# A change to a kernel

A Trainium2 kernel in Tile for eight cores. Each change is traced through the code before it is run; then its result is given, and at the end why.

## The inputs

From the reference program:

~~~python
D_MODEL = 1024
BATCH = 1
SEQ = 1024
DEPTH = 1
GRID_W = 64
CTX_LEN = 256
F_GROUPS = 4
F_GROUP_DIM = 128
F_WIDTH = F_GROUPS * F_GROUP_DIM
DN_HEADS = 8
DN_HEAD_DIM = 128
DN_WIDTH = DN_HEADS * DN_HEAD_DIM
CONV_K = 3
CHUNK = 64
N_DIR = 2
IN_SPLITS = (F_WIDTH, F_WIDTH, 3 * DN_WIDTH, DN_WIDTH, N_DIR * DN_HEADS, N_DIR * DN_HEADS, D_MODEL, D_MODEL)
IN_COLS = sum(IN_SPLITS)
IN_OFFSETS = tuple(int(o) for o in np.cumsum(IN_SPLITS)[:-1])
DEEPNORM_ALPHA = (2 * DEPTH) ** 0.25
DEEPNORM_BETA = (8 * DEPTH) ** -0.25
EPS = 1e-6
kernel_name = 'hybrid_fourier_deltanet_dit'
_drawn_inputs = setup_float32
def setup_float32(seed: int = 0) -> dict:
    key = jax.random.key(0)
    ks = jax.random.split(key, 17)
    f32 = jnp.float32
    def nrm(k, shape, scale):
        return jax.random.normal(k, shape, f32) * scale
    x = nrm(ks[0], (BATCH, SEQ, D_MODEL), 1.0)
    c = nrm(ks[1], (BATCH, D_MODEL), 1.0)
    ctx = nrm(ks[2], (BATCH, CTX_LEN, D_MODEL), 1.0)
    c_ctx = nrm(ks[3], (D_MODEL,), 1.0)
    w_mod = nrm(ks[4], (DEPTH, D_MODEL, 3 * D_MODEL), 0.5 * D_MODEL ** -0.5)
    b_mod = nrm(ks[5], (DEPTH, 3 * D_MODEL), 0.02)
    w_in = nrm(ks[6], (DEPTH, D_MODEL, IN_COLS), D_MODEL ** -0.5)
    conv_w = nrm(ks[7], (DEPTH, CONV_K, 3 * DN_WIDTH), CONV_K ** -0.5)
    a_log = jnp.log(jax.random.uniform(ks[8], (DEPTH, N_DIR, DN_HEADS), f32, 1.0, 16.0))
    dt = jnp.exp(jax.random.uniform(ks[9], (DEPTH, N_DIR, DN_HEADS), f32, math.log(1e-3), math.log(1e-1)))
    dt_bias = dt + jnp.log(-jnp.expm1(-dt))
    dn_norm_w = 1.0 + nrm(ks[10], (DEPTH, DN_HEAD_DIM), 0.02)
    w_dn_out = nrm(ks[11], (DEPTH, DN_WIDTH, D_MODEL), DEEPNORM_BETA * DN_WIDTH ** -0.5)
    w_fmix = nrm(ks[12], (DEPTH, F_GROUPS, F_GROUP_DIM, F_GROUP_DIM), F_GROUP_DIM ** -0.5)
    w_f_out = nrm(ks[13], (DEPTH, F_WIDTH, D_MODEL), DEEPNORM_BETA * F_WIDTH ** -0.5)
    w_out = nrm(ks[14], (DEPTH, D_MODEL, D_MODEL), DEEPNORM_BETA * D_MODEL ** -0.5)
    ln_g = 1.0 + nrm(ks[15], (DEPTH, D_MODEL), 0.02)
    ln_b = nrm(ks[16], (DEPTH, D_MODEL), 0.02)
    return {'x': x, 'c': c, 'ctx': ctx, 'c_ctx': c_ctx, 'w_mod': w_mod, 'b_mod': b_mod,
            'w_in': w_in, 'conv_w': conv_w, 'a_log': a_log, 'dt_bias': dt_bias,
            'dn_norm_w': dn_norm_w, 'w_dn_out': w_dn_out, 'w_fmix': w_fmix, 'w_f_out': w_f_out,
            'w_out': w_out, 'ln_g': ln_g, 'ln_b': ln_b}
def setup_float32(seed=0):
    import zlib
    import numpy as np
    out = dict(_drawn_inputs(seed))
    spreads = {}
    factors = {'ctx': 8.0,
     'c_ctx': 8.0,
     'b_mod': 8.0,
     'a_log': 8.0,
     'dt_bias': 6.395,
     'dn_norm_w': 180.849,
     'ln_g': 22.608,
     'ln_b': 23.165,
     'w_fmix': 4.782,
     'w_f_out': 4.876}
    for name, (base, spread) in spreads.items():
        noise = np.random.default_rng([zlib.crc32(name.encode()), seed]).standard_normal(out[name].shape)
        drawn = base * np.exp(spread * noise) if base else spread * noise
        out[name] = jnp.asarray(drawn.astype(out[name].dtype))
    for name, factor in factors.items():
        out[name] = (out[name] * factor).astype(out[name].dtype)
    return out
def setup_inputs():
    return {k: jnp.asarray(v).astype(jnp.bfloat16) for k, v in setup_float32(0).items()}
~~~

## The kernel

This version passes the check below.

~~~python
import numpy as np
import ml_dtypes
from concourse import bass, mybir
BF = mybir.dt.bfloat16
F32 = mybir.dt.float32
ACTF = mybir.ActivationFunctionType
ALU = mybir.AluOpType
ET = mybir.EngineType
EPS = 1e-6
ALPHA = 2.0 ** 0.25
CORES = ("core_a", "core_b", "hbm")
GROUPS = [list(range(8))]
NCH = 10
DIRS = (0, 1)
OFF_F, OFF_FG, OFF_Q, OFF_K, OFF_V, OFF_G, OFF_B, OFF_RF, OFF_RD = (
    0, 512, 1024, 2048, 3072, 4096, 5120, 5152, 6176)
def input_shard_spec():
    return {
        "x": (None, CORES, None),
        "ctx": (None, CORES, None),
        "w_mod": (None, None, CORES),
        "b_mod": (None, CORES),
        "a_log": (None, None, CORES),
        "dt_bias": (None, None, CORES),
        "w_fmix": (None, ("core_a", "core_b"), None, None),
    }
def _pos_embedding():
    rows, cols, dim = 16, 64, 1024
    quarter = dim // 4
    omega = (1.0 / (10000.0 ** (np.arange(quarter, dtype=np.float32) / quarter))).astype(np.float32)
    pr = np.arange(rows, dtype=np.float32)[:, None] * omega
    pc = np.arange(cols, dtype=np.float32)[:, None] * omega
    er = np.concatenate([np.sin(pr), np.cos(pr)], axis=-1)
    ec = np.concatenate([np.sin(pc), np.cos(pc)], axis=-1)
    pe = np.concatenate([np.broadcast_to(er[:, None, :], (rows, cols, dim // 2)),
                         np.broadcast_to(ec[None, :, :], (rows, cols, dim // 2))], axis=-1)
    return np.ascontiguousarray(pe.reshape(rows * cols, dim)).astype(ml_dtypes.bfloat16)
def _masks():
    p = np.arange(128)
    c32 = np.arange(32)
    r = p % 32
    blocks = {}
    blocks["ident"] = np.eye(128)
    blocks["ones"] = np.ones((128, 128))
    lower = (p[:, None] > p[None, :]).astype(np.float64)
    for d in DIRS:
        incl = (p[:, None] <= p[None, :]) if d == 0 else (p[:, None] >= p[None, :])
        blocks[f"U{d}"] = incl.astype(np.float64)
        blocks[f"SL{d}"] = lower if d == 0 else lower.T
        strict_t = lower.T if d == 0 else lower
        same32 = (p[:, None] // 32) == (p[None, :] // 32)
        blocks[f"BD{d}"] = strict_t * same32
        rb, cb = p[None, :] // 32, p[:, None] // 32
        if d == 0:
            off = (rb % 2 == 1) & (cb == rb - 1)
        else:
            off = (rb % 2 == 0) & (cb == rb + 1)
        blocks[f"OFF{d}"] = off.astype(np.float64)
    blocks["IC"] = (r[:, None] == c32[None, :]).astype(np.float64)
    for d in DIRS:
        j, i = r[:, None], c32[None, :]
        if d == 0:
            blocks[f"M1T{d}"] = -((i % 2 == 1) & (j == i - 1)).astype(np.float64)
        else:
            blocks[f"M1T{d}"] = -((i % 2 == 0) & (j == i + 1)).astype(np.float64)
        for b in (2, 4, 8, 16):
            ib, jb = r[:, None] // b, c32[None, :] // b
            if d == 0:
                m = (ib % 2 == 1) & (jb == ib - 1)
            else:
                m = (ib % 2 == 0) & (jb == ib + 1)
            blocks[f"L{d}_{b}"] = -m.astype(np.float64)
    off, cols, n = {}, [], 0
    for k, v in blocks.items():
        off[k] = (n, v.shape[1])
        cols.append(v)
        n += v.shape[1]
    return off, np.concatenate(cols, axis=1).astype(ml_dtypes.bfloat16)
def _dft():
    n = np.arange(1024)
    d = np.arange(128)
    a128 = 2 * np.pi * ((d[:, None] * d[None, :]) % 128) / 128
    cs = np.concatenate([np.cos(a128), -np.sin(a128)], axis=1) / np.sqrt(128.0)
    tabs = []
    for hf in range(2):
        t = 2 * np.arange(257) - hf
        ang = 2 * np.pi * ((n[:, None] * t[None, :]) % 1024) / 1024
        tab = np.stack([np.cos(ang), np.sin(ang)], axis=0) / np.sqrt(1024.0)
        tabs.append(tab.reshape(2, 8, 128, 257).transpose(2, 0, 1, 3).reshape(128, 2 * 8 * 257))
    tn = np.concatenate(tabs, axis=0)
    return cs.astype(ml_dtypes.bfloat16), np.ascontiguousarray(tn).astype(ml_dtypes.bfloat16)
def kernel(tc, ins, outs):
    nc = tc.nc
    V, A, P, T, S = nc.vector, nc.scalar, nc.gpsimd, nc.tensor, nc.sync
    out = outs[0]
    moff, mask_np = _masks()
    cs_np, tn_np = _dft()
    pos_d = nc.inline_tensor(_pos_embedding(), name="pos_tab")
    mask_d = nc.inline_tensor(mask_np, name="mask_tab")
    cs_d = nc.inline_tensor(cs_np, name="cs_tab")
    tn_d = nc.inline_tensor(tn_np, name="tn_tab")
    pid = S.partition_id()
    vpid = V.partition_id()
    tpid = T.partition_id()
    SHARE = dict(
        gm00="x_sb", gm01="xn", gm10="ctx_sb", gm11="cn", Nbd0="x_sb", Nbd1="xn", Noff0="ctx_sb", Noff1="cn", XT0="mine", E0="pos", Y0="wmod",
        wdn0="recvA", wdn1="recvB", oev="hx",
        wout0="raw_k", wout1="sq_k", wout2="raw_v", wout3="raw_q", wout4="act_v", wout5="sq_q", wout6="act_k", wout7="act_q",
        gT="w_k", sig_rf="w_q", oall="w_g", mT="w_v", om="w_fg", sfa="w_rf", sda="w_rd",
        xh="knat", tf="x_sb", fsend="xl", lng="pos", lnb="E1", St0="Kg0", St1="NT1", gbc="ctx2",
        AQ0="NT0", og10="th0", og11="th1", td0="osq0", td1="osq1", zn0="osq0", zn1="osq1", xn640="hc", y640="osq0", xn641="osq1", y641="zg",
    )
    with (
        tc.sbuf_pool(name="wrk", bufs=1) as wrk,
        tc.psum_pool(name="pbig", bufs=4) as pbig,
        tc.psum_pool(name="pfil", bufs=2) as pfil,
        tc.psum_pool(name="pms", bufs=2) as pms,
    ):
        def sb(shape, dt, name):
            return wrk.tile(shape, dt, name=name, tag=SHARE.get(name, name))
        def big(shape, name):
            return pbig.tile(shape, F32, name=name, tag="big")
        def fil(shape, name):
            return pfil.tile(shape, F32, name=name, tag="fil")
        def ms(shape, name, dt=F32):
            return pms.tile(shape, dt, name=name, tag="ms")
        x_sb = sb([128, 1024], BF, "x_sb")
        pos = sb([128, 1024], BF, "pos")
        ctx_sb = sb([32, 1024], BF, "ctx_sb")
        masks = sb([128, mask_np.shape[1]], BF, "masks")
        identt = sb([128, 128], BF, "identt")
        rows = sb([32, 128], BF, "rows")
        wmod = sb([128, 8, 384], BF, "wmod")
        w4r = sb([128, 8, 4, 8], BF, "w4r")
        dtb = sb([128, 2], BF, "dtb")
        alog = sb([128, 2], BF, "alog")
        w_in = ins["w_in"][0].rearrange("(k p) c -> p k c", p=128)
        wcol = {n: sb([128, 8, 128], BF, "w_" + n) for n in ("k", "v", "q", "g", "fg", "rf", "rd")}
        def load_w(name, off):
            return S.dma_start(out=wcol[name][:], in_=w_in[:, :, bass.ds(off, 128)])
        S.dma_start(out=ctx_sb[:], in_=ins["ctx"][0])
        A.dma_start(out=identt[:], in_=mask_d[:, 0:128])
        S.dma_start(out=x_sb[:], in_=ins["x"][0])
        A.dma_start(out=rows[13:21, :], in_=ins["c"][0].rearrange("(k p) -> k p", p=128))
        S.dma_start(out=pos[:], in_=pos_d[bass.ds(pid * 128, 128), :])
        A.dma_start(out=rows[21:29, :], in_=ins["c_ctx"][:].rearrange("(k p) -> k p", p=128))
        S.dma_start(out=wmod[:], in_=ins["w_mod"][0].rearrange("(k p) c -> p k c", p=128))
        A.dma_start(out=rows[10:13, :], in_=ins["b_mod"][0].rearrange("(k p) -> k p", p=128))
        S.dma_start(out=rows[0:9, :], in_=ins["conv_w"][0].rearrange("j (s c) -> (j s) c", c=1024)[:, bass.ds(pid * 128, 128)])
        A.dma_start(out=rows[9:10, :], in_=ins["dn_norm_w"][:])
        S.dma_start(out=w4r[:].rearrange("p k j h -> p k (j h)"), in_=w_in[:, :, OFF_B:OFF_B + 32])
        load_w("k", OFF_K + pid * 128)
        A.dma_start(out=dtb[:], in_=ins["dt_bias"][:, :, 0].partition_broadcast(128))
        A.dma_start(out=alog[:], in_=ins["a_log"][:, :, 0].partition_broadcast(128))
        ident = identt[:]
        def mk(name):
            o, n = moff[name]
            return masks[:, o:o + n]
        nhalf = sb([128, 16], F32, "nhalf")
        P.memset(nhalf[:], -0.5)
        onesb = sb([128, 1], BF, "onesb")
        P.memset(onesb[:], 1.0)
        def rsqrt(o, a, n):
            return P.tensor_tensor(out=o, in0=a, in1=nhalf[:a.shape[0], 0:n], op=ALU.pow)
        def finish_stats(st, n, name):
            mv = sb([n, 2], F32, name + "_mv")
            V.bn_aggr(out=mv[:], in_=st[:])
            ve = sb([n, 1], F32, name + "_ve")
            V.tensor_scalar(out=ve[:], in0=mv[:, 1:2], scalar1=EPS, scalar2=None, op0=ALU.add)
            rs = sb([n, 1], F32, name + "_rs")
            rsqrt(rs[:], ve[:], 1)
            return mv, rs
        mine = sb([128, 8, 160], BF, "mine")
        cn = sb([32, 1024], BF, "cn")
        stc = sb([32, 2, 6], F32, "lc_st")
        for h in range(2):
            V.bn_stats(out=stc[:, h, :], in_=ctx_sb[:, 512 * h:512 * h + 512])
        mvc, rsc = finish_stats(stc, 32, "lc")
        V.tensor_scalar(out=cn[:], in0=ctx_sb[:], scalar1=mvc[:, 0:1], scalar2=rsc[:, 0:1], op0=ALU.subtract, op1=ALU.mult)
        tpc = ms([128, 8, 32], "tpc", BF)
        for k in range(8):
            T.transpose(tpc[:, k, :], cn[:, k * 128:(k + 1) * 128], ident[0:32, 0:32])
        V.tensor_copy(out=mine[:, :, 128:160], in_=tpc[:])
        xp = sb([128, 1024], F32, "xp")
        st = sb([128, 2, 6], F32, "lx_st")
        for h in range(2):
            hs = slice(512 * h, 512 * h + 512)
            V.tensor_tensor(out=xp[:, hs], in0=x_sb[:, hs], in1=pos[:, hs], op=ALU.add)
            V.bn_stats(out=st[:, h, :], in_=xp[:, hs])
        mvx, rsx = finish_stats(st, 128, "lx")
        xn = sb([128, 1024], BF, "xn")
        for h in range(2):
            hs = slice(512 * h, 512 * h + 512)
            V.tensor_scalar(out=xn[:, hs], in0=xp[:, hs], scalar1=mvx[:, 0:1], scalar2=rsx[:, 0:1], op0=ALU.subtract, op1=ALU.mult)
            tpx = ms([128, 4, 128], f"tpx{h}", BF)
            for k in range(4):
                T.transpose(tpx[:, k, :], xn[:, (4 * h + k) * 128:(4 * h + k + 1) * 128], ident)
            (A.copy if h else V.tensor_copy)(out=mine[:, 4 * h:4 * h + 4, 0:128], in_=tpx[:])
        tpr = ms([128, 32], "tpr", BF)
        T.transpose(tpr[:, 0:29], rows[0:29, :], ident[0:29, 0:29])
        cols = sb([128, 32], F32, "cols")
        V.tensor_copy(out=cols[:, 0:29], in_=tpr[:, 0:29])
        scv = sb([128, 2, 8], BF, "scv")
        cth = sb([128, 16], F32, "cth")
        A.activation(out=cth[:], in_=cols[:, 13:29], func=ACTF.Tanh, scale=0.5)
        V.scalar_tensor_tensor(out=cth[:], in0=cth[:], scalar=1.0, in1=cols[:, 13:29], op0=ALU.add, op1=ALU.mult)
        V.tensor_scalar(out=scv[:].rearrange("p s k -> p (s k)"), in0=cth[:], scalar1=0.5, scalar2=None, op0=ALU.mult)
        mps = ms([128, 3, 2], "mps")
        for t in range(3):
            for k in range(8):
                T.matmul(mps[:, t, :], lhsT=wmod[:, k, t * 128:(t + 1) * 128], rhs=scv[:, :, k], start=(k == 0), stop=(k == 7))
        mmine = sb([128, 3, 2], F32, "mmine")
        V.tensor_tensor(out=mmine[:], in0=mps[:], in1=cols[:, 10:13].unsqueeze(2).to_broadcast([128, 3, 2]), op=ALU.add)
        recvA = sb([128, 2, 8, 2, 160], BF, "recvA")
        recvB = sb([128, 2, 8, 2, 160], BF, "recvB")
        recv = [recvA[:, 0], recvA[:, 1], recvB[:, 0], recvB[:, 1]]
        mods = sb([128, 8, 3, 2], F32, "mods")
        with tc.collective(replica_groups=GROUPS, shared_outs=[recvA[:], recvB[:], mods[:]], sems=5) as cc:
            pat = "R p k f -> S p R k f"
            for i in range(4):
                cc.remote_dma_broadcast_einops(recv[i], mine[:, 2 * i:2 * i + 2, :], remote_sem=cc.sems[i], repeat=pat)
                if i == 0:
                    cc.remote_dma_broadcast_einops(mods[:], mmine[:], remote_sem=cc.sems[4], repeat="R p t f -> S p R t f")
            for i in range(4):
                cc.wait_inc(cc.sems[i], 16, acquire=[recv[i]])
                if i == 0:
                    cc.wait_inc(cc.sems[4], 16, acquire=[mods[:]])
        modt = mods[:].rearrange("p r t f -> p (r t) f")
        sc1 = sb([128, 8, 2], F32, "sc1")
        V.tensor_scalar(out=sc1[:], in0=modt[:, 8:16, :], scalar1=1.0, scalar2=None, op0=ALU.add)
        hx = sb([128, 8, 1024], BF, "hx")
        hc = sb([128, 8, 256], BF, "hc")
        for k in range(8):
            r = recv[k // 2]
            V.tensor_scalar(out=hx[:, k, :].rearrange("p (r f) -> p r f", r=8), in0=r[:, :, k % 2, 0:128],
                            scalar1=sc1[:, k, 0:1], scalar2=modt[:, k, 0:1], op0=ALU.mult, op1=ALU.add)
            A.activation(out=hc[:, k, :].rearrange("p (r f) -> p r f", r=8), in_=r[:, :, k % 2, 128:160],
                         func=ACTF.Identity, scale=sc1[:, k, 1:2], bias=modt[:, k, 1:2])
        V.tensor_copy(out=masks[0:1, 0:1], in_=recvA[0:1, 0, 0, 0, 0:1])
        first = S.dma_start(out=masks[:], in_=mask_d[:, :])
        cs = sb([128, 256], BF, "cs")
        tn = sb([128, 2, 8, 257], BF, "tn")
        wfm = sb([128, 128], BF, "wfm")
        wfo = sb([128, 4, 1024], BF, "wfo")
        wf = sb([128, 8, 512], BF, "wf")
        with tc.issue_after(first.ins):
            load_w("v", OFF_V + pid * 128)
            load_w("q", OFF_Q + pid * 128)
            S.dma_start(out=wf[:], in_=w_in[:, :, OFF_F:OFF_F + 512])
            load_w("fg", OFF_FG + (pid // 2) * 128)
            load_w("g", OFF_G + pid * 128)
            S.dma_start(out=cs[:], in_=cs_d[:, :])
            S.dma_start(out=wfm[:], in_=ins["w_fmix"][0, 0])
            S.dma_start(out=tn[:], in_=tn_d[bass.ds((pid % 2) * 128, 128), :].rearrange("p (s a t) -> p s a t", s=2, a=8))
            load_w("rf", OFF_RF + pid * 128)
            load_w("rd", OFF_RD + pid * 128)
            S.dma_start(out=wfo[:], in_=ins["w_f_out"][0].rearrange("(g p) d -> p g d", p=128))
        dconv = sb([128, 9, 128], BF, "dconv")
        V.tensor_tensor(out=dconv[:], in0=ident.unsqueeze(1).to_broadcast([128, 9, 128]),
                        in1=cols[:, 0:9].unsqueeze(2).to_broadcast([128, 9, 128]), op=ALU.mult)
        w4 = sb([128, 8, 4], BF, "w4")
        V.tensor_copy(out=w4[:].unsqueeze(3), in_=w4r[:, :, :, bass.ds(vpid, 1)])
        def project(name, evac, alloc=fil):
            for h in range(2):
                ps = alloc([128, 512], f"pj_{name}{h}")
                for k in range(8):
                    T.matmul(ps[:], lhsT=wcol[name][:, k, :], rhs=hx[:, k, h * 512:(h + 1) * 512], start=(k == 0), stop=(k == 7))
                evac(h, ps)
        raw, act = {}, {}
        def raw_proj(name, alloc, ctx=True):
            n0 = 257 if ctx else 0
            rt = sb([128, n0 + 1027 - (0 if ctx else 1)], BF, "raw_" + name)
            raw[name] = rt
            if ctx:
                P.memset(rt[:, 0:1], 0.0)
                P.memset(rt[:, 257:259], 0.0)
                P.memset(rt[:, 1283:1284], 0.0)
                psc = alloc([128, 256], f"pjc_{name}")
                for k in range(8):
                    T.matmul(psc[:], lhsT=wcol[name][:, k, :], rhs=hc[:, k, :], start=(k == 0), stop=(k == 7))
                A.copy(out=rt[:, 1:257], in_=psc[:])
                o = 259
            else:
                P.memset(rt[:, 0:1], 0.0)
                P.memset(rt[:, 1025:1026], 0.0)
                o = 1
            project(name, lambda h, ps: A.copy(out=rt[:, o + h * 512:o + (h + 1) * 512], in_=ps[:]), alloc)
        def conv(name, si, after, alloc=fil):
            rt = raw[name]
            ctx = name != "q"
            at = sb([128, 1280 if ctx else 1024], BF, "act_" + name)
            act[name] = at
            for (src, dst, n) in (((1, 0, 256), (259, 256, 512), (771, 768, 512)) if ctx else ((1, 0, 512), (513, 512, 512))):
                cp = alloc([128, 512], f"cv_{name}{src}")
                for j in range(3):
                    T.matmul(cp[:, 0:n], lhsT=dconv[:, j * 3 + si, :], rhs=rt[:, src + j - 1:src + j - 1 + n], start=(j == 0), stop=(j == 2))
                if after is None:
                    th = sb([128, 512], F32, f"th{(src > 1) * 1}")
                    A.activation(out=th[:, 0:n], in_=cp[:, 0:n], func=ACTF.Tanh, scale=0.5)
                    V.scalar_tensor_tensor(out=at[:, dst:dst + n], in0=th[:, 0:n], scalar=1.0, in1=cp[:, 0:n], op0=ALU.add, op1=ALU.mult)
                    continue
                with tc.issue_after(after.ins):
                    A.activation(out=at[:, dst:dst + n], in_=cp[:, 0:n], func=ACTF.Silu)
        ps4 = ms([128, NCH, 4], "ps4")
        for ch in range(NCH):
            for k in range(8):
                lt = hc[:, k, ch * 128:(ch + 1) * 128] if ch < 2 else hx[:, k, (ch - 2) * 128:(ch - 1) * 128]
                T.matmul(ps4[:, ch, :], lhsT=lt, rhs=w4[:, k, :], start=(k == 0), stop=(k == 7))
        raw4 = sb([128, NCH, 4], F32, "raw4")
        V.tensor_copy(out=raw4[:], in_=ps4[:])
        raw_proj("k", big)
        ps = fil([128, 512], "pj_f")
        for k in range(8):
            T.matmul(ps[:], lhsT=hx[:, k, bass.ds(tpid * 128, 128)], rhs=wf[:, k, :], start=(k == 0), stop=(k == 7))
        fsend = sb([128, 4, 2, 128], BF, "fsend")
        A.copy(out=fsend[:], in_=ps[:].rearrange("p (g c) -> p g c", g=4).unsqueeze(2).to_broadcast([128, 4, 2, 128]))
        fnat = sb([128, 8, 128], BF, "fnat")
        with tc.collective(replica_groups=GROUPS, shared_outs=[fnat[:]], sems=1) as cc:
            (s0,) = cc.sems
            cc.remote_dma_broadcast_einops(fnat[:], fsend[:].rearrange("p g e c -> p (g e) c"), remote_sem=s0, rearrange="R p S f -> S p R f")
            cc.wait_inc(s0, 16, acquire=[fnat[:]])
        gx = sb([128, 8], BF, "gx")
        V.tensor_copy(out=gx[:], in_=modt[:, 16:24, 0])
        gbc = sb([128, 1024], BF, "gbc")
        for h in range(2):
            ps = fil([128, 4, 128], f"gb{h}")
            for i in range(4):
                T.matmul(ps[:, i, :], lhsT=gx[:, 4 * h + i:4 * h + i + 1].to_broadcast([128, 128]), rhs=ident, start=True, stop=True)
            A.copy(out=gbc[:, h * 512:(h + 1) * 512], in_=ps[:].rearrange("p a b -> p (a b)"))
        sm = lambda name, dt=F32: sb([128, 2, NCH], dt, name)
        bview = raw4[:, :, 0:2].rearrange("p c d -> p d c")
        dview = raw4[:, :, 2:4].rearrange("p c d -> p d c")
        y = sm("y")
        V.tensor_tensor(out=y[:], in0=dview, in1=dtb[:].unsqueeze(2).to_broadcast([128, 2, NCH]), op=ALU.add)
        ya = sm("ya")
        V.scalar_tensor_tensor(out=ya[:], in0=y[:], scalar=-1.0, in1=y[:], op0=ALU.mult, op1=ALU.max)
        ea = sm("ea")
        A.activation(out=ea[:], in_=ya[:], func=ACTF.Exp, scale=-1.0)
        w1 = sm("w1")
        V.tensor_scalar(out=w1[:], in0=ea[:], scalar1=1.0, scalar2=None, op0=ALU.add)
        lw = sm("lw")
        A.activation(out=lw[:], in_=w1[:], func=ACTF.Ln)
        nea = sb([128, 2], F32, "nea")
        if True:
            A.activation(out=nea[:], in_=alog[:], func=ACTF.Exp)
        eb = sm("eb")
        A.activation(out=eb[:], in_=bview, func=ACTF.Exp, scale=-1.0)
        rd = sm("rdd")
        V.tensor_scalar(out=rd[:], in0=w1[:], scalar1=-1.0, scalar2=1e-30, op0=ALU.add, op1=ALU.add)
        V.reciprocal(out=rd[:], in_=rd[:])
        lo = sm("lo")
        V.tensor_scalar(out=lo[:], in0=ea[:], scalar1=0.5, scalar2=1.0, op0=ALU.mult, op1=ALU.add)
        V.reciprocal(out=lo[:], in_=lo[:])
        V.tensor_tensor(out=rd[:], in0=rd[:], in1=lw[:], op=ALU.mult)
        V.tensor_tensor(out=rd[:], in0=rd[:], in1=lo[:], op=ALU.max)
        V.scalar_tensor_tensor(out=rd[:], in0=rd[:], scalar=1.0, in1=ea[:], op0=ALU.min, op1=ALU.mult)
        V.scalar_tensor_tensor(out=y[:], in0=y[:], scalar=0.0, in1=rd[:], op0=ALU.max, op1=ALU.add)
        gp = sm("gp")
        V.scalar_tensor_tensor(out=gp[:], in0=y[:], scalar=-1.0, in1=nea[:].unsqueeze(2).to_broadcast([128, 2, NCH]), op0=ALU.mult, op1=ALU.mult)
        ph, pl = sm("ph", BF), sm("pl", BF)
        V.tensor_copy(out=ph[:], in_=gp[:])
        V.tensor_tensor(out=pl[:], in0=gp[:], in1=ph[:], op=ALU.subtract)
        cps = ms([128, 3, 2, NCH], "cps")
        for d in DIRS:
            for q, m in ((0, f"U{d}"), (1, f"SL{d}"), (2, "ones")):
                T.matmul(cps[:, q, d, :], lhsT=mk(m), rhs=ph[:, d, :], start=True, stop=False)
                T.matmul(cps[:, q, d, :], lhsT=mk(m), rhs=pl[:, d, :], start=False, stop=True)
        ecum = sb([128, 3, 2, NCH], F32, "ecum")
        A.activation(out=ecum[:], in_=cps[:], func=ACTF.Exp)
        negc = sm("negc")
        V.tensor_scalar(out=negc[:], in0=ecum[:, 0], scalar1=-1.0, scalar2=None, op0=ALU.mult)
        ET_ = [sb([128, NCH, 128], BF, f"E{d}") for d in DIRS]
        lastexp = None
        for d in DIRS:
            gm = [sb([128, NCH, 128], BF, f"gm{d}{si}") for si in range(2)]
            for si, (eng, src) in enumerate(((V, ph), (P if d else V, pl))):
                eng.tensor_tensor(out=gm[si][:], in0=mk(f"U{d}").unsqueeze(1).to_broadcast([128, NCH, 128]),
                                  in1=src[:, d, :].unsqueeze(2).to_broadcast([128, NCH, 128]), op=ALU.mult)
            for c0, n in ((0, 4), (4, 3), (7, 3)):
                ps = big([128, 4, 128], f"g{d}{c0}")
                for si in range(2):
                    T.matmul(ps[:, 0:n, :], lhsT=mk(f"SL{d}"), rhs=gm[si][:, c0:c0 + n, :], start=(si == 0), stop=(si == 1))
                lastexp = A.activation(out=ET_[d][:, c0:c0 + n, :], in_=ps[:, 0:n, :], func=ACTF.Exp)
        conv("k", 1, None, big)
        kT = act["k"]
        ssp = ms([128, 20], "ssp")
        sqk = sb([128, 1280], BF, "sq_k")
        for (o, n) in ((0, 256), (256, 512), (768, 512)):
            V.tensor_tensor(out=sqk[:, o:o + n], in0=kT[:, o:o + n], in1=kT[:, o:o + n], op=ALU.mult)
        for ch in range(NCH):
            T.matmul(ssp[:, ch:ch + 1], lhsT=sqk[:, ch * 128:(ch + 1) * 128], rhs=onesb[:], start=True, stop=True)
        ssk = sb([128, 10], F32, "ssk")
        V.tensor_scalar(out=ssk[:], in0=ssp[:, 0:10], scalar1=4.0 * EPS, scalar2=None, op0=ALU.add)
        rk2 = sb([128, 10], F32, "rk2")
        V.reciprocal(out=rk2[:], in_=ssk[:])
        cc_ = sm("cc")
        V.tensor_scalar(out=eb[:], in0=eb[:], scalar1=1.0, scalar2=None, op0=ALU.add)
        V.reciprocal(out=cc_[:], in_=eb[:])
        V.tensor_tensor(out=cc_[:], in0=cc_[:], in1=rk2[:].unsqueeze(1).to_broadcast([128, 2, NCH]), op=ALU.mult)
        cdk = sm("cdk")
        V.tensor_tensor(out=cdk[:], in0=cc_[:], in1=ecum[:, 1], op=ALU.mult)
        NT = [sb([128, NCH, 128], BF, f"NT{d}") for d in DIRS]
        kkp = []
        for c0, n in ((0, 4), (4, 4), (8, 2)):
            ps = big([128, 4, 128], f"kk{c0}")
            for i in range(n):
                sl = slice((c0 + i) * 128, (c0 + i + 1) * 128)
                T.matmul(ps[:, i, :], lhsT=kT[:, sl], rhs=kT[:, sl], start=True, stop=True)
            kkp.append((c0, n, ps))
        Nbd, Noff = {}, {}
        XT = [sb([128, NCH, 128], BF, f"XT{d}") for d in DIRS]
        for d in DIRS:
            P.memset(XT[d][:], 0.0)
        for d in DIRS:
            for c0, n, ps in kkp:
                for i in range(n):
                    ch = c0 + i
                    V.scalar_tensor_tensor(out=NT[d][:, ch, :], in0=ps[:, i, :], scalar=cc_[:, d, ch:ch + 1],
                                           in1=ET_[d][:, ch, :], op0=ALU.mult, op1=ALU.mult)
            Nbd[d] = sb([128, NCH, 128], BF, f"Nbd{d}")
            Noff[d] = sb([128, NCH, 128], BF, f"Noff{d}")
            V.tensor_tensor(out=Nbd[d][:], in0=NT[d][:], in1=mk(f"BD{d}").unsqueeze(1).to_broadcast([128, NCH, 128]), op=ALU.mult)
            P.tensor_tensor(out=ET_[d][:], in0=ET_[d][:], in1=mk(f"U{d}").unsqueeze(1).to_broadcast([128, NCH, 128]), op=ALU.mult)
            P.tensor_tensor(out=Noff[d][:], in0=NT[d][:], in1=mk(f"OFF{d}").unsqueeze(1).to_broadcast([128, NCH, 128]), op=ALU.mult)
        knat = sb([128, NCH, 128], BF, "knat")
        for c0, n in ((0, 5), (5, 5)):
            t = ms([128, 8, 128], f"tk{c0}", BF)
            for i in range(n):
                T.transpose(t[:, i, :], kT[:, (c0 + i) * 128:(c0 + i + 1) * 128], ident)
            A.copy(out=knat[:, c0:c0 + n, :], in_=t[:, 0:n, :])
        Xc = {}
        def expand(d, xtc):
            for qd in range(4):
                sl = slice(32 * qd, 32 * qd + 32)
                (V.tensor_copy, A.copy, V.tensor_copy, A.copy)[qd](out=XT[d][sl, :, sl], in_=xtc[sl, :, :])
        for d in DIRS:
            xtc = sb([128, NCH, 32], BF, f"yc{d}")
            for qd in range(4):
                sl = slice(32 * qd, 32 * qd + 32)
                V.tensor_tensor(out=xtc[sl, :, :], in0=Nbd[d][sl, :, sl], in1=mk(f"M1T{d}")[sl, :].unsqueeze(1).to_broadcast([32, NCH, 32]), op=ALU.mult)
            xt2 = sb([128, NCH, 32], BF, f"xtd{d}")
            V.tensor_tensor(out=xt2[:], in0=xtc[:], in1=mk("IC").unsqueeze(1).to_broadcast([128, NCH, 32]), op=ALU.add)
            xc = sb([128, NCH, 32], BF, f"xc{d}_1")
            V.transpose(out=xc[:].rearrange("p c f -> p (c f)"), in_=xt2[:].rearrange("p c f -> p (c f)"))
            expand(d, xt2)
            Xc[d] = xc
        for b in (2, 4, 8, 16):
            for d in DIRS:
                yp = big([128, NCH, 32], f"yp{d}{b}")
                for ch in range(NCH):
                    T.matmul(yp[:, ch, :], lhsT=Nbd[d][:, ch, :], rhs=Xc[d][:, ch, :], start=True, stop=True)
                yc = sb([128, NCH, 32], BF, f"yc{d}")
                V.tensor_tensor(out=yc[:], in0=yp[:], in1=mk(f"L{d}_{b}").unsqueeze(1).to_broadcast([128, NCH, 32]), op=ALU.mult)
                zp = big([128, NCH, 32], f"zp{d}{b}")
                T.matmul(zp[:], lhsT=ident, rhs=Xc[d][:], start=True, stop=False)
                for ch in range(NCH):
                    T.matmul(zp[:, ch, :], lhsT=XT[d][:, ch, :], rhs=yc[:, ch, :], start=False, stop=(ch == NCH - 1))
                xc = sb([128, NCH, 32], BF, f"xc{d}_{(b in (4, 16)) * 1}")
                A.copy(out=xc[:], in_=zp[:])
                xt = sb([128, NCH, 32], BF, f"xtd{d}")
                V.transpose(out=xt[:].rearrange("p c f -> p (c f)"), in_=xc[:].rearrange("p c f -> p (c f)"))
                expand(d, xt)
                Xc[d] = xc
        for d in DIRS:
            yp = big([128, NCH, 32], f"y32{d}")
            for ch in range(NCH):
                T.matmul(yp[:, ch, :], lhsT=Noff[d][:, ch, :], rhs=Xc[d][:, ch, :], start=True, stop=True)
            yc = sb([128, NCH, 32], BF, f"yc{d}")
            A.mul(yc[:], yp[:], -1.0)
            zp = big([128, NCH, 32], f"z32{d}")
            pairs = ((1, 0), (3, 2)) if d == 0 else ((0, 1), (2, 3))
            for ch in range(NCH):
                for (rb, cb) in pairs:
                    T.matmul(zp[32 * cb:32 * cb + 32, ch, :], lhsT=yc[:, ch, :], rhs=XT[d][:, ch, 32 * rb:32 * rb + 32], start=True, stop=True)
            for (rb, cb) in pairs:
                V.tensor_copy(out=XT[d][32 * cb:32 * cb + 32, :, 32 * rb:32 * rb + 32], in_=zp[32 * cb:32 * cb + 32, :, :])
        for d in DIRS:
            C0 = slice(0, 64) if d == 0 else slice(64, 128)
            R0 = slice(64, 128) if d == 0 else slice(0, 64)
            tn64 = ms([128, NCH, 64], f"tn64{d}", BF)
            for ch in range(NCH):
                T.transpose(tn64[C0, ch, :], XT[d][C0, ch, C0], ident[C0, C0])
            xn64 = sb([128, NCH, 64], BF, f"xn64{d}")
            A.copy(out=xn64[C0], in_=tn64[C0])
            y64 = sb([128, NCH, 64], BF, f"y64{d}")
            for c0 in (0, 5):
                yp = big([128, 5, 64], f"y64p{d}{c0}")
                for i in range(5):
                    T.matmul(yp[R0, i, :], lhsT=NT[d][C0, c0 + i, R0], rhs=xn64[C0, c0 + i, :], start=True, stop=True)
                V.tensor_scalar(out=y64[R0, c0:c0 + 5, :], in0=yp[R0], scalar1=-1.0, scalar2=None, op0=ALU.mult)
            for c0 in (0, 5):
                zp = big([128, 5, 64], f"z64p{d}{c0}")
                for i in range(5):
                    T.matmul(zp[C0, i, :], lhsT=y64[R0, c0 + i, :], rhs=XT[d][R0, c0 + i, R0], start=True, stop=True)
                A.copy(out=XT[d][C0, c0:c0 + 5, R0], in_=zp[C0])
        raw_proj("v", fil)
        conv("v", 2, lastexp)
        raw_proj("q", fil, ctx=False)
        conv("q", 0, lastexp)
        qT, vT = act["q"], act["v"]
        rkn = sb([128, 10], F32, "rkn")
        rsqrt(rkn[:], ssk[:], 10)
        kn = sb([128, 10], F32, "kn")
        V.tensor_tensor(out=kn[:], in0=rkn[:], in1=ssk[:], op=ALU.mult)
        vnat = sb([128, NCH, 128], BF, "vnat")
        qe = [sb([128, 8, 128], BF, f"qe{d}") for d in DIRS]
        Kg = [sb([128, NCH, 128], BF, f"Kg{d}") for d in DIRS]
        QKd = [sb([128, NCH, 2, 128], BF, f"QKd{d}") for d in DIRS]
        for d in DIRS:
            for ch in range(NCH):
                V.tensor_scalar(out=Kg[d][:, ch, :], in0=knat[:, ch, :], scalar1=negc[:, d, ch:ch + 1], scalar2=None, op0=ALU.mult)
                P.tensor_scalar(out=QKd[d][:, ch, 1, :], in0=knat[:, ch, :], scalar1=cdk[:, d, ch:ch + 1], scalar2=1.0, op0=ALU.mult, op1=ALU.mult)
        for c0, n in ((0, 5), (5, 5)):
            t = pfil.tile([128, 8, 128], BF, name=f"tv{c0}", tag="fil")
            for i in range(n):
                T.transpose(t[:, i, :], vT[:, (c0 + i) * 128:(c0 + i + 1) * 128], ident)
            for i in range(n):
                A.mul(vnat[:, c0 + i, :], t[:, i, :], kn[:, c0 + i:c0 + i + 1])
        tq = pfil.tile([128, 8, 128], BF, name="tq", tag="fil")
        for i in range(8):
            T.transpose(tq[:, i, :], qT[:, i * 128:(i + 1) * 128], ident)
        for d in DIRS:
            for i in range(8):
                A.mul(qe[d][:, i, :], tq[:, i, :], ecum[:, 0, d, 2 + i:3 + i])
        for c0 in (2, 6):
            ps = fil([128, 4, 128], f"qk{c0}")
            for i in range(4):
                ch = c0 + i
                T.matmul(ps[:, i, :], lhsT=kT[:, ch * 128:(ch + 1) * 128], rhs=qT[:, (ch - 2) * 128:(ch - 1) * 128], start=True, stop=True)
            for d in DIRS:
                for i in range(4):
                    ch = c0 + i
                    V.scalar_tensor_tensor(out=QKd[d][:, ch, 0, :], in0=ps[:, i, :], scalar=cc_[:, d, ch:ch + 1],
                                           in1=ET_[d][:, ch, :], op0=ALU.mult, op1=ALU.mult)
        sqq = sb([128, 1024], BF, "sq_q")
        P.tensor_tensor(out=sqq[:], in0=qT[:], in1=qT[:], op=ALU.mult)
        ssq = fil([128, 8], "ssq")
        for ch in range(8):
            T.matmul(ssq[:, ch:ch + 1], lhsT=sqq[:, ch * 128:(ch + 1) * 128], rhs=onesb[:], start=True, stop=True)
        qeps = sb([128, 8], F32, "qeps")
        V.tensor_scalar(out=qeps[:], in0=ssq[:], scalar1=EPS, scalar2=128.0 * EPS, op0=ALU.add, op1=ALU.mult)
        wout = []
        for k in range(8):
            t = sb([128, 1024], BF, f"wout{k}")
            S.dma_start(out=t[:], in_=ins["w_out"][0, 128 * k:128 * k + 128, :])
            wout.append(t)
        for k in range(8):
            P.tensor_tensor(out=wout[k][:], in0=wout[k][:], in1=gbc[:], op=ALU.mult)
        Y = [sb([128, NCH, 256], BF, f"Y{d}") for d in DIRS]
        AQ = [sb([128, NCH, 256], BF, f"AQ{d}") for d in DIRS]
        order = {0: list(range(NCH)), 1: [1, 0] + list(range(9, 1, -1))}
        cnt = 0
        for p in range(5):
            for d in DIRS:
                c0 = 2 * p if d == 0 or p == 0 else 10 - 2 * p
                ps = big([128, 2, 256], f"yy{d}{p}")
                for i in range(2):
                    T.matmul(ps[:, i, 0:128], lhsT=XT[d][:, c0 + i, :], rhs=vnat[:, c0 + i, :], start=True, stop=True)
                    T.matmul(ps[:, i, 128:256], lhsT=XT[d][:, c0 + i, :], rhs=Kg[d][:, c0 + i, :], start=True, stop=True)
                (A.copy if cnt % 2 else V.tensor_copy)(out=Y[d][:, c0:c0 + 2, :], in_=ps[:])
                cnt += 1
        for p in range(5):
            for d in DIRS:
                c0 = 2 * p if d == 0 or p == 0 else 10 - 2 * p
                lo_ = 0 if p else 128
                ps = big([128, 2, 256], f"aq{d}{p}")
                for i in range(2):
                    ch = c0 + i
                    if p:
                        T.matmul(ps[:, i, 0:128], lhsT=qe[d][:, ch - 2, :], rhs=ident, start=True, stop=False)
                        T.matmul(ps[:, i, 0:128], lhsT=Y[d][:, ch, 128:256], rhs=QKd[d][:, ch, 0, :], start=False, stop=True)
                    T.matmul(ps[:, i, 128:256], lhsT=Y[d][:, ch, 128:256], rhs=QKd[d][:, ch, 1, :], start=True, stop=True)
                (A.copy if cnt % 3 else V.tensor_copy)(out=AQ[d][:, c0:c0 + 2, lo_:256], in_=ps[:, :, lo_:256])
                cnt += 1
        St = [sb([128, NCH + 1, 128], BF, f"St{d}") for d in DIRS]
        for step in range(NCH - 1):
            for d in DIRS:
                ch = order[d][step]
                ps = (big if d else ms)([128, 128], f"s{d}{step}")
                T.matmul(ps[:], lhsT=QKd[d][:, ch, 1, :], rhs=Y[d][:, ch, 0:128], start=True, stop=(step == 0))
                if step > 0:
                    T.matmul(ps[:], lhsT=AQ[d][:, ch, 128:256], rhs=St[d][:, step, :], start=False, stop=True)
                if step == 0:
                    V.tensor_copy(out=St[d][:, 1, :], in_=ps[:])
                    continue
                V.scalar_tensor_tensor(out=St[d][:, step + 1, :], in0=St[d][:, step, :], scalar=ecum[:, 2, d, ch:ch + 1], in1=ps[:], op0=ALU.mult, op1=ALU.add)
        gT = sb([128, 1024], BF, "gT")
        def act_after(*a, **k):
            with tc.issue_after(lastexp.ins):
                return A.activation(*a, **k)
        fgT = sb([128, 512], BF, "fgT")
        ps = fil([128, 512], "pj_fg")
        for k in range(8):
            T.matmul(ps[:].unsqueeze(2), lhsT=wcol["fg"][:, k, :],
                     rhs=hx[:, k, :].rearrange("p (m h) -> p m h", h=2)[:, :, bass.ds(tpid % 2, 1)], start=(k == 0), stop=(k == 7))
        act_after(out=fgT[:], in_=ps[:], func=ACTF.Silu)
        W2 = sb([128, 3, 128], BF, "W2")
        ps = fil([128, 2, 128], "w2p")
        for i in range(2):
            T.matmul(ps[:, i, :], lhsT=cs[:, i * 128:(i + 1) * 128], rhs=wfm[:], start=True, stop=True)
        A.copy(out=W2[:, 0:2, :], in_=ps[:])
        A.mul(W2[:, 2, :], ps[:, 1, :], -1.0)
        rT = {}
        for name in ("rf", "rd"):
            rt = sb([128, 8, 128], BF, "sig_" + name)
            def evac_r(h, ps, rt=rt):
                th = sb([128, 512], F32, f"th{h}")
                act_after(out=th[:], in_=ps[:], func=ACTF.Tanh, scale=0.5)
                P.tensor_scalar(out=rt[:, 4 * h:4 * h + 4, :].rearrange("p s t -> p (s t)"), in0=th[:], scalar1=0.5, scalar2=0.5, op0=ALU.mult, op1=ALU.add)
            project(name, evac_r)
            rT[name] = rt
        PcS = sb([128, 2, 257], BF, "PcS")
        for i in range(2):
            ps = fil([128, 257], f"dft{i}")
            for a in range(8):
                T.matmul(ps[:], lhsT=fnat[:, a, :], rhs=tn[:, i, a, :], start=(a == 0), stop=(a == 7))
            A.copy(out=PcS[:, i, :], in_=ps[:])
        ps = fil([128, 512], "mix2p")
        T.matmul(ps[:, 0:256], lhsT=W2[:, 0, :], rhs=PcS[:, 0, bass.ds(tpid % 2, 256)], start=True, stop=False)
        T.matmul(ps[:, 0:256], lhsT=W2[:, 1, :], rhs=PcS[:, 1, bass.ds(tpid % 2, 256)], start=False, stop=True)
        T.matmul(ps[:, 256:512], lhsT=W2[:, 0, :], rhs=PcS[:, 0, 256:0:-1], start=True, stop=False)
        T.matmul(ps[:, 256:512], lhsT=W2[:, 2, :], rhs=PcS[:, 1, 256:0:-1], start=False, stop=True)
        fm = sb([128, 8, 64], BF, "fm")
        V.tensor_tensor(out=fm[:].rearrange("p s t -> p (s t)"), in0=ps[:], in1=fgT[:], op=ALU.mult)
        project("g", lambda h, ps: act_after(out=gT[:, h * 512:(h + 1) * 512], in_=ps[:], func=ACTF.Silu))
        fall = sb([128, 8, 64], BF, "fall")
        sfa = sb([128, 8, 128], BF, "sfa")
        sda = sb([128, 8, 128], BF, "sda")
        with tc.collective(replica_groups=GROUPS, shared_outs=[fall[:], sfa[:], sda[:]], sems=1) as cc:
            (s0,) = cc.sems
            pat = "R p S f -> S p R f"
            cc.remote_dma_broadcast_einops(fall[:], fm[:], remote_sem=s0, rearrange=pat)
            cc.remote_dma_broadcast_einops(sfa[:], rT["rf"][:], remote_sem=s0, rearrange=pat)
            cc.remote_dma_broadcast_einops(sda[:], rT["rd"][:], remote_sem=s0, rearrange=pat)
            cc.wait_inc(s0, 48, acquire=[fall[:], sfa[:], sda[:]])
        wdn = [sb([128, 4, 1024], BF, f"wdn{i}") for i in range(2)]
        for i in range(2):
            S.dma_start(out=wdn[i][:], in_=ins["w_dn_out"][0, 512 * i:512 * i + 512, :].rearrange("(k p) d -> p k d", p=128))
        lng = sb([128, 1024], BF, "lng")
        lnb = sb([128, 1024], BF, "lnb")
        S.dma_start(out=lng[:], in_=ins["ln_g"][0].partition_broadcast(128))
        S.dma_start(out=lnb[:], in_=ins["ln_b"][0].partition_broadcast(128))
        xh = sb([128, 1024], BF, "xh")
        xl = sb([128, 1024], BF, "xl")
        P.tensor_scalar(out=xh[:], in0=xp[:], scalar1=ALPHA, scalar2=1.0, op0=ALU.mult, op1=ALU.mult)
        V.scalar_tensor_tensor(out=xl[:], in0=xp[:], scalar=ALPHA, in1=xh[:], op0=ALU.mult, op1=ALU.subtract)
        tf = sb([128, 8, 128], BF, "tf")
        for h in range(2):
            ps = fil([128, 4, 128], f"yf{h}")
            for i in range(4):
                for g in range(4):
                    T.matmul(ps[:, i, :].rearrange("p (t r) -> p t r", r=2), lhsT=wfo[:, g, (4 * h + i) * 128:(4 * h + i + 1) * 128],
                             rhs=fall[:, 2 * g:2 * g + 2, :].rearrange("p r t -> p t r"), start=(g == 0), stop=(g == 3))
            V.tensor_tensor(out=tf[:, 4 * h:4 * h + 4, :], in0=ps[:], in1=sfa[:, 4 * h:4 * h + 4, :], op=ALU.mult)
        ogT = sb([128, 8, 128], BF, "ogT")
        for hi_, chs in enumerate(((2, 3, 4, 5), (0, 1, 6, 7))):
            ps = big([128, 4, 128], f"o{hi_}")
            first = True
            for i, cx in enumerate(chs):
                for d in DIRS:
                    T.matmul(ps[:, i, :], lhsT=Y[d][:, cx + 2, 0:128], rhs=QKd[d][:, cx + 2, 0, :], start=first, stop=False)
                    first = False
            for i, cx in enumerate(chs):
                ch = cx + 2
                for d in DIRS:
                    T.matmul(ps[:, i, :], lhsT=St[d][:, order[d].index(ch), :], rhs=AQ[d][:, ch, 0:128], start=False, stop=(d == 1 and i == 3))
            pv = lambda t, i0, n: t[:, chs[i0]:chs[i0] + n]
            osq = sb([128, 4, 128], BF, f"osq{hi_}")
            A.activation(out=osq[:], in_=ps[:], func=ACTF.Square)
            og1 = sb([128, 4, 128], F32, f"og1{hi_}")
            msp = ms([128, 4], f"ms{hi_}")
            for i in range(4):
                T.matmul(msp[:, i:i + 1], lhsT=osq[:, i, :], rhs=onesb[:], start=True, stop=True)
            sv = sb([128, 4], F32, f"sv{hi_}")
            for i0 in (0, 2):
                V.scalar_tensor_tensor(out=sv[:, i0:i0 + 2], in0=msp[:, i0:i0 + 2], scalar=1.0 / 128, in1=qeps[:, chs[i0]:chs[i0] + 2], op0=ALU.mult, op1=ALU.add)
            rh = sb([128, 4], BF, f"rh{hi_}")
            rsqrt(rh[:], sv[:], 4)
            for i0 in (0, 2):
                V.scalar_tensor_tensor(out=og1[:, i0:i0 + 2, :], in0=ps[:, i0:i0 + 2, :], scalar=cols[:, 9:10],
                                       in1=gT[:].rearrange("p (a b) -> p a b", a=8)[:, chs[i0]:chs[i0] + 2, :], op0=ALU.mult, op1=ALU.mult)
            sbp = big([128, 4, 128], f"sb{hi_}")
            for i in range(4):
                T.matmul(sbp[:, i, :], lhsT=rh[:, i:i + 1].to_broadcast([128, 128]), rhs=ident, start=True, stop=True)
            for i0 in (0, 2):
                V.tensor_tensor(out=ogT[:, chs[i0]:chs[i0] + 2, :], in0=og1[:, i0:i0 + 2, :], in1=sbp[:, i0:i0 + 2, :], op=ALU.mult)
        oall = sb([128, 8, 128], BF, "oall")
        with tc.collective(replica_groups=GROUPS, shared_outs=[oall[:]], sems=1) as cc:
            (s0,) = cc.sems
            cc.remote_dma_broadcast_einops(oall[:], ogT[:], remote_sem=s0, rearrange="R p S f -> S p R f")
            cc.wait_inc(s0, 16, acquire=[oall[:]])
        mT = sb([128, 8, 128], BF, "mT")
        zps = []
        for h in range(2):
            ps = big([128, 512], f"zo{h}")
            hs = slice(h * 512, (h + 1) * 512)
            T.matmul(ps[:], lhsT=ident, rhs=xh[:, hs], start=True, stop=False)
            T.matmul(ps[:], lhsT=ident, rhs=xl[:, hs], start=False, stop=False)
            zps.append(ps)
        for h in range(2):
            ps = fil([128, 4, 128], f"yd{h}")
            for i in range(4):
                for k in range(8):
                    T.matmul(ps[:, i, :], lhsT=wdn[k // 4][:, k % 4, (4 * h + i) * 128:(4 * h + i + 1) * 128], rhs=oall[:, k, :], start=(k == 0), stop=(k == 7))
            tmp = sb([128, 4, 128], BF, f"td{h}")
            V.tensor_tensor(out=tmp[:], in0=ps[:], in1=sda[:, 4 * h:4 * h + 4, :], op=ALU.mult)
            V.tensor_tensor(out=mT[:, 4 * h:4 * h + 4, :], in0=tmp[:], in1=tf[:, 4 * h:4 * h + 4, :], op=ALU.add)
        st = sb([128, 2, 6], F32, "fst")
        for kh in range(2):
            for h in range(2):
                for k in range(4 * kh, 4 * kh + 4):
                    T.matmul(zps[h][:], lhsT=mT[:, k, :], rhs=wout[k][:, h * 512:(h + 1) * 512], start=False, stop=(k == 7))
        for h in range(2):
            V.bn_stats(out=st[:, h, :], in_=zps[h][:])
        mv, rs = finish_stats(st, 128, "lf")
        nmr = sb([128, 1], F32, "nmr")
        V.scalar_tensor_tensor(out=nmr[:], in0=mv[:, 0:1], scalar=-1.0, in1=rs[:], op0=ALU.mult, op1=ALU.mult)
        om = sb([128, 1024], BF, "om")
        for h in range(2):
            hs = slice(h * 512, (h + 1) * 512)
            zn = sb([128, 512], BF, f"zn{h}")
            if h:
                A.activation(out=zn[:], in_=zps[h][:], func=ACTF.Identity, scale=rs[:, 0:1], bias=nmr[:, 0:1])
            else:
                V.tensor_scalar(out=zn[:], in0=zps[h][:], scalar1=mv[:, 0:1], scalar2=rs[:, 0:1], op0=ALU.subtract, op1=ALU.mult)
            zg = sb([128, 512], BF, "zg")
            V.tensor_tensor(out=zg[:], in0=zn[:], in1=lng[:, hs], op=ALU.mult)
            V.tensor_tensor(out=om[:, hs], in0=zg[:], in1=lnb[:, hs], op=ALU.add)
        oev = sb([128, 2, 8, 512], BF, "oev")
        with tc.collective(replica_groups=GROUPS, shared_outs=[oev[:]], sems=2) as cc:
            for h in range(2):
                cc.remote_dma_broadcast_einops(oev[:, h], om[:, h * 512:(h + 1) * 512], remote_sem=cc.sems[h], repeat="R p f -> S p R f")
            for h in range(2):
                cc.wait_inc(cc.sems[h], 16, acquire=[oev[:, h]])
        for h in range(2):
            S.dma_start(out=out[0].rearrange("(r p) f -> p r f", p=128)[:, :, h * 512:(h + 1) * 512], in_=oev[:, h])
~~~

## The check

Each version is built for the chip and then run in the instruction-level simulator with its race detector on. The run must end, and the outputs must be finite and agree with the reference within bounds. A version can fail by a data race, a semaphore race, a deadlock, NaN or inf, wrong values, a read of memory that it has not written, or a refusal by the build. The simulator fills memory that was never written with NaN and refuses most reads of bytes that still belong to an earlier tile. Tile gives a tile its slot at its first write; tiles of one tag take their slots in the order in which the code first writes them, while other ready work may be reordered; a deadlock over slots is found when the kernel is built.

## Change 1, to the kernel above

~~~diff
--- before.py
+++ after.py
@@ -112,7 +112,8 @@
     )
     with (
         tc.sbuf_pool(name="wrk", bufs=1) as wrk,
-        tc.psum_pool(name="pbig", bufs=4) as pbig,
+        tc.psum_pool(name="pbig", bufs=3) as pbig,
+        tc.psum_pool(name="pnat", bufs=1) as pnat,
         tc.psum_pool(name="pfil", bufs=2) as pfil,
         tc.psum_pool(name="pms", bufs=2) as pms,
     ):
@@ -122,6 +123,8 @@
             return pbig.tile(shape, F32, name=name, tag="big")
         def fil(shape, name):
             return pfil.tile(shape, F32, name=name, tag="fil")
+        def nat(shape, name, dt=F32):
+            return pnat.tile(shape, dt, name=name, tag="nat")
         def ms(shape, name, dt=F32):
             return pms.tile(shape, dt, name=name, tag="ms")
         x_sb = sb([128, 1024], BF, "x_sb")
@@ -232,7 +235,7 @@
         hc = sb([128, 8, 256], BF, "hc")
         for k in range(8):
             r = recv[k // 2]
-            V.tensor_scalar(out=hx[:, k, :].rearrange("p (r f) -> p r f", r=8), in0=r[:, :, k % 2, 0:128],
+            lastmod = V.tensor_scalar(out=hx[:, k, :].rearrange("p (r f) -> p r f", r=8), in0=r[:, :, k % 2, 0:128],
                             scalar1=sc1[:, k, 0:1], scalar2=modt[:, k, 0:1], op0=ALU.mult, op1=ALU.add)
             A.activation(out=hc[:, k, :].rearrange("p (r f) -> p r f", r=8), in_=r[:, :, k % 2, 128:160],
                          func=ACTF.Identity, scale=sc1[:, k, 1:2], bias=modt[:, k, 1:2])
@@ -259,7 +262,8 @@
         V.tensor_tensor(out=dconv[:], in0=ident.unsqueeze(1).to_broadcast([128, 9, 128]),
                         in1=cols[:, 0:9].unsqueeze(2).to_broadcast([128, 9, 128]), op=ALU.mult)
         w4 = sb([128, 8, 4], BF, "w4")
-        V.tensor_copy(out=w4[:].unsqueeze(3), in_=w4r[:, :, :, bass.ds(vpid, 1)])
+        with tc.issue_after(lastmod.ins):
+            V.tensor_copy(out=w4[:].unsqueeze(3), in_=w4r[:, :, :, bass.ds(vpid, 1)])
         def project(name, evac, alloc=fil):
             for h in range(2):
                 ps = alloc([128, 512], f"pj_{name}{h}")
@@ -327,6 +331,7 @@
             for i in range(4):
                 T.matmul(ps[:, i, :], lhsT=gx[:, 4 * h + i:4 * h + i + 1].to_broadcast([128, 128]), rhs=ident, start=True, stop=True)
             A.copy(out=gbc[:, h * 512:(h + 1) * 512], in_=ps[:].rearrange("p a b -> p (a b)"))
+        conv("k", 1, None, big)
         sm = lambda name, dt=F32: sb([128, 2, NCH], dt, name)
         bview = raw4[:, :, 0:2].rearrange("p c d -> p d c")
         dview = raw4[:, :, 2:4].rearrange("p c d -> p d c")
@@ -381,7 +386,6 @@
                 for si in range(2):
                     T.matmul(ps[:, 0:n, :], lhsT=mk(f"SL{d}"), rhs=gm[si][:, c0:c0 + n, :], start=(si == 0), stop=(si == 1))
                 lastexp = A.activation(out=ET_[d][:, c0:c0 + n, :], in_=ps[:, 0:n, :], func=ACTF.Exp)
-        conv("k", 1, None, big)
         kT = act["k"]
         ssp = ms([128, 20], "ssp")
         sqk = sb([128, 1280], BF, "sq_k")
@@ -420,7 +424,8 @@
             Nbd[d] = sb([128, NCH, 128], BF, f"Nbd{d}")
             Noff[d] = sb([128, NCH, 128], BF, f"Noff{d}")
             V.tensor_tensor(out=Nbd[d][:], in0=NT[d][:], in1=mk(f"BD{d}").unsqueeze(1).to_broadcast([128, NCH, 128]), op=ALU.mult)
-            P.tensor_tensor(out=ET_[d][:], in0=ET_[d][:], in1=mk(f"U{d}").unsqueeze(1).to_broadcast([128, NCH, 128]), op=ALU.mult)
+            for ch in range(2, NCH):
+                P.scalar_tensor_tensor(out=ET_[d][:, ch, :], in0=ET_[d][:, ch, :], scalar=cc_[:, d, ch:ch + 1], in1=mk(f"U{d}"), op0=ALU.mult, op1=ALU.mult)
             P.tensor_tensor(out=Noff[d][:], in0=NT[d][:], in1=mk(f"OFF{d}").unsqueeze(1).to_broadcast([128, NCH, 128]), op=ALU.mult)
         knat = sb([128, NCH, 128], BF, "knat")
         for c0, n in ((0, 5), (5, 5)):
@@ -511,30 +516,27 @@
                 V.tensor_scalar(out=Kg[d][:, ch, :], in0=knat[:, ch, :], scalar1=negc[:, d, ch:ch + 1], scalar2=None, op0=ALU.mult)
                 P.tensor_scalar(out=QKd[d][:, ch, 1, :], in0=knat[:, ch, :], scalar1=cdk[:, d, ch:ch + 1], scalar2=1.0, op0=ALU.mult, op1=ALU.mult)
         for c0, n in ((0, 5), (5, 5)):
-            t = pfil.tile([128, 8, 128], BF, name=f"tv{c0}", tag="fil")
+            t = nat([128, 8, 128], f"tv{c0}", BF)
             for i in range(n):
                 T.transpose(t[:, i, :], vT[:, (c0 + i) * 128:(c0 + i + 1) * 128], ident)
             for i in range(n):
                 A.mul(vnat[:, c0 + i, :], t[:, i, :], kn[:, c0 + i:c0 + i + 1])
-        tq = pfil.tile([128, 8, 128], BF, name="tq", tag="fil")
+        tq = nat([128, 8, 128], "tq", BF)
         for i in range(8):
             T.transpose(tq[:, i, :], qT[:, i * 128:(i + 1) * 128], ident)
         for d in DIRS:
             for i in range(8):
                 A.mul(qe[d][:, i, :], tq[:, i, :], ecum[:, 0, d, 2 + i:3 + i])
         for c0 in (2, 6):
-            ps = fil([128, 4, 128], f"qk{c0}")
+            ps = nat([128, 4, 128], f"qk{c0}")
             for i in range(4):
                 ch = c0 + i
                 T.matmul(ps[:, i, :], lhsT=kT[:, ch * 128:(ch + 1) * 128], rhs=qT[:, (ch - 2) * 128:(ch - 1) * 128], start=True, stop=True)
             for d in DIRS:
-                for i in range(4):
-                    ch = c0 + i
-                    V.scalar_tensor_tensor(out=QKd[d][:, ch, 0, :], in0=ps[:, i, :], scalar=cc_[:, d, ch:ch + 1],
-                                           in1=ET_[d][:, ch, :], op0=ALU.mult, op1=ALU.mult)
+                V.tensor_tensor(out=QKd[d][:, c0:c0 + 4, 0, :], in0=ps[:], in1=ET_[d][:, c0:c0 + 4, :], op=ALU.mult)
         sqq = sb([128, 1024], BF, "sq_q")
         P.tensor_tensor(out=sqq[:], in0=qT[:], in1=qT[:], op=ALU.mult)
-        ssq = fil([128, 8], "ssq")
+        ssq = nat([128, 8], "ssq")
         for ch in range(8):
             T.matmul(ssq[:, ch:ch + 1], lhsT=sqq[:, ch * 128:(ch + 1) * 128], rhs=onesb[:], start=True, stop=True)
         qeps = sb([128, 8], F32, "qeps")
~~~

### Trace

**1. Hunks in order.**
- Pools: `pbig` goes from 4 bufs to 3, and `pnat` (1 buf, tag "nat") is added with helper `nat`.
- `lastmod` names the `hx` modulation instruction.
- The `w4` copy goes under `issue_after(lastmod.ins)`.
- `conv("k", 1, None, big)` moves from after the "g" loop to before the softplus; it touches tags "big", "th0", "th1" and `act_k`.
- The Pool mask of `ET_[d]` becomes eight `P.scalar_tensor_tensor` per direction, chunks 2..9, with `cc_` folded in.
- `tv0`, `tv5`, `tq`, `qk2`, `qk6` and `ssq` move from "fil" to "nat".
- The `QKd` slot-0 write becomes one `V.tensor_tensor` per direction and group.

**2. PSUM total.** 3 + 1 + 2 + 2 = 8 banks. The Trainium skill's PSUM page gives eight banks of 2 KiB per partition. A `tv` or `tq` tile is 8·128·2 = 2048 bytes, `qk` is 4·128·4 = 2048, and `ssq` is 32. Each fits one bank, so the pools fit exactly.

**3. Does any stretch hold more than three "big" tiles?** The longest list is `kkp`: `kk0`, `kk4`, `kk8`, all three read by
`V.scalar_tensor_tensor(out=NT[d][:, ch, :], in0=ps[:, i, :], ...)` for d=0 and again for d=1. That is three live tiles in three slots. The next big tile in code order is `yp02`, which must wait until the d=1 `NT` reads of one of these three tiles end. Do those reads need anything behind `yp02`? They need `cc_` (from `ssp`, tag "ms", and `eb`), `ET_[1]` (from "g" tiles written before `kk0`), and `NT1`'s slot, whose later tenant is `St1`. Nothing there comes from a later big tile, so there is no cycle.

**4. Some of the remaining big users, by hand.**
- Block inverse, b=2: `yp02` is read into `yc`, `zp02` into `xc`, then `yp12` and `zp12`. The fourth takes the first's slot after `yc` is written, and that read depends only on `yp02` and masks.
- 64-blocks: `y64p00`, `y64p05`, `z64p00`, `z64p05`. The fourth reuses `y64p00`, which was emptied by the `y64` write.
- Scan, d=1: each `s1{step}` is emptied by its own `St` update.
- Output: `o0` and `sb0` are live together, then `o1`. `sb1` takes `o0`'s slot once `og10` and `osq0` have read it; these reads need `gT`, `cols` and `qeps`, not `sb1`.
- End: `zo0` and `zo1` stay live through the last `bn_stats` and normalisation; no big tile follows.
No trip needs four at once.

**5. The single "nat" slot.** The order is `tv0`, `tv5`, `tq`, `qk2`, `qk6`, `ssq`.
- `tv0` is emptied by `A.mul(vnat[:, c0 + i, :], t[:, i, :], kn[...])`. `kn` comes from `rkn` on Pool and `ssk`, both independent of "nat".
- `tq` is emptied through `ecum`, written long before.
- `qk2` is emptied by the two new `V.tensor_tensor`, needing `ET_`; `qk6` likewise.
- `ssq` needs `sqq`, from Pool out of `qT`, and is emptied into `qeps`.
Is any evacuation waiting for a "fil" tile that now follows? `vT` and `qT` come from "fil" tiles that precede `tv0` in code. The next "fil" tile, `pj_fg`, no longer waits for these at all. The slot turns over linearly.

**6. Earlier `conv("k")`.** It reads `raw["k"]` and `dconv`. The former is written by `raw_proj("k", big)` and its memsets, above the new place; the latter is written before `w4`. `act["k"]` is set before `kT = act["k"]`. Runs by hand: (1,0,256) uses `th0`; (259,256,512) uses `th1`; (771,768,512) uses `th1` again after the second `scalar_tensor_tensor` has read it. The destination covers 0..1279, the full tile. `after is None` takes the Tanh branch and never touches `lastexp`, which is not yet set there. Its "big" tiles now precede the "g" tiles: raw matrices first, conv next, then `g00`. The conv chain needs no gate tile, so the order is satisfiable. Later tenants of "th0", "th1" and `act_k` stay later.

**7. `issue_after(lastmod.ins)`.** The loop leaves `lastmod` at k=7, a Vector instruction; the wrapped copy is also Vector. The edge would cycle only if `hx` depended on `w4`; it reads `recv`, `sc1`, `modt`. `w4` is first read by `ps4`, afterwards in code. The `.ins` form is that of `lastexp` and `first`.

**8. Is the folded scale applied to the right readers?** `NT[d]` must read the unscaled `ET_[d]`. In the same pass of `for d in DIRS` the ten `NT` reads come first, and the Pool in-place write follows as a tracked write after read across engines. d=1 has its own `ET_[1]`. The other reader is `QKd`, with `ET_[d][:, c0:c0 + 4, :]` for c0 = 2 and 6, hence chunks 2..5 and 6..9, exactly the scaled range 2..9. Chunks 0 and 1 keep an unmasked table; does anything read them later? `QKd[..., 0, :]` is used with `cx + 2` or under `if p`, so chunks 2..9 only. Closed.

**9. Arithmetic.** Old: ps · cc · bf16(E·U). New: ps · bf16(E·cc·U). The scalar is per partition, the key index, the same in both, and each is multiplied once. No additional rounding step appears; the rounding point moves. bf16 has fp32's exponent range, so `cc_` up to 1/(4·EPS)-like sizes cannot overflow it. Values agree to bf16 accuracy.

**10. Operand legality.** `V.tensor_tensor`: in0 PSUM fp32 [128,4,128], in1 SBUF bf16 [128,4,128], output SBUF with chunk step 256 elements. One PSUM input, as the PSUM page requires. `P.scalar_tensor_tensor`: all operands are SBUF, start partition 0, fp32 pointer scalar [128,1], bf16 tensors. GpSimd's PSUM ban is not touched. Is the opcode itself accepted on Pool? The printed code has `P.tensor_tensor` and `P.tensor_scalar` with pointer scalars, but this fused form only on Vector; the Trainium skill does not say whether Pool takes it. This stays open as a build risk.

**11. Pool after Pool.** The eight writes touch disjoint chunks, each reading and writing its own partitions, so core k meets only its own 16. The GPSIMD page's warning on cross-core reads does not apply. `Noff` reads `NT`, not `ET_`.

**12. Weighing.** Slots, ordering, ranges and values all follow through. The riskiest new access is the in-place scale of `ET_[d]` against the `NT` reads; it is closed by the code order within one `d` pass and the chunk range `range(2, NCH)` matching `c0 in (2, 6)`. The one open point is the build accepting the fused instruction on Pool, which no printed line refutes. The forecast is that this version passes, with a build refusal as the main alternative.

Verdict before the run: it passes the check (chance of passing: 68 in 100).

### Result

The version was refused by the build.

~~~text
ValueError: I-601: Engine Pool is invalid for TensorScalarPtr instruction. Must be DVE. A scalar_tensor_tensor runs only on the Vector engine (DVE), and the compiler refuses the program. Use nc.vector.scalar_tensor_tensor
~~~

## Trying a fix

Step 10 left open exactly this: I-601 refuses `P.scalar_tensor_tensor`, the line writing `ET_[d][:, ch, :]`, as TensorScalarPtr on Engine Pool. No other printed Pool call is fused so. Keeping the fold on Pool needs the old `U` mask product, then `P.tensor_scalar` with `cc_`, the form `QKd` slot 1 already uses.

~~~diff
--- before.py
+++ after.py
@@ -425,6 +425,7 @@
             Noff[d] = sb([128, NCH, 128], BF, f"Noff{d}")
             V.tensor_tensor(out=Nbd[d][:], in0=NT[d][:], in1=mk(f"BD{d}").unsqueeze(1).to_broadcast([128, NCH, 128]), op=ALU.mult)
+            P.tensor_tensor(out=ET_[d][:], in0=ET_[d][:], in1=mk(f"U{d}").unsqueeze(1).to_broadcast([128, NCH, 128]), op=ALU.mult)
             for ch in range(2, NCH):
-                P.scalar_tensor_tensor(out=ET_[d][:, ch, :], in0=ET_[d][:, ch, :], scalar=cc_[:, d, ch:ch + 1], in1=mk(f"U{d}"), op0=ALU.mult, op1=ALU.mult)
+                P.tensor_scalar(out=ET_[d][:, ch, :], in0=ET_[d][:, ch, :], scalar1=cc_[:, d, ch:ch + 1], scalar2=1.0, op0=ALU.mult, op1=ALU.mult)
             P.tensor_tensor(out=Noff[d][:], in0=NT[d][:], in1=mk(f"OFF{d}").unsqueeze(1).to_broadcast([128, NCH, 128]), op=ALU.mult)
         knat = sb([128, NCH, 128], BF, "knat")
~~~

Both Pool forms stand in the kernel that passed, so I-601 should go. `U` holds only 0 and 1, so the mask product adds no rounding; the scaling rounds once. Both writes follow the `NT` reads, and each partition is read and written in place. No space is added. The refusal may have hidden a fault in the three-slot `pbig`, the single `nat` slot or the moved conv, but their orders have no cycle. A pass is likely. Chance of passing: 90 in 100.

The patched version passed the check.

The run confirms that the build takes the patched lines and that the whole change passes; the patched version was not run on a chip. No hunk was tested alone. The patch cures the fault: both Pool calls are in accepted forms and the fold stays. It gives up the single fused pass and masks chunks 0 and 1 again. Issuing the original fused call on `V` is another possible repair, which was not run. The try says that the fold on Pool "needs" the mask product and then the scaling; that order is not required, since the same two calls could also scale first and mask afterwards.

## Why change 1 failed

The rule comes from the message: `scalar_tensor_tensor` runs only on the Vector engine, whatever the values, slots or order. `P` is `nc.gpsimd`. Before the change these lines were protected because the mask was a plain `P.tensor_tensor` and each `scalar_tensor_tensor` stood on `V`.

On a chip. The build refuses this version, so no program exists and nothing reaches a chip.

The trace in hindsight. Step 10 reached the place and left it open. Step 12 then rested on an acceptance "which no printed line refutes", taking the lack of a prohibition as enough for a pass.

The code gave a strong hint: every `scalar_tensor_tensor` in the passing kernel is on `V`, while `P` has only `memset`, `tensor_tensor` and `tensor_scalar`. Even `xh` and `xl`, which are adjacent, are split that way: `P.tensor_scalar` for the first, `V.scalar_tensor_tensor` for the second. Step 10 noted that this fused form stands only on Vector, and step 12 still counted a refusal only as the main alternative to a pass.

Step 9 is false where it says "No additional rounding step appears". Masking a bf16 table by zeros and ones is exact, so the old code rounded only at the `QKd` store; the fold adds a bf16 rounding of E·cc before that store. The patched version has the same rounding and passes, so it is not the fault. The bound that step 9 gives for `cc_` is right, since `ssk` is at least `4.0 * EPS`. Step 4 wrongly lists `qeps` among the needs of the reads of `o0`: it feeds only `sv`, which does not change the slot argument. The slot steps 2 to 5 agree with the patched version, which keeps those pools.

To carry over. When a change issues an operation on another engine, check that the build accepts that operation there. The same call on that engine in a passing kernel is good evidence; its absence proves nothing, but leaves the point open. `scalar_tensor_tensor` is accepted only on the Vector engine, although `tensor_tensor` and `tensor_scalar` are accepted on Pool too.
